# A change to a kernel

A Trainium2 kernel in Tile. Each change is traced through the code before it is run; then its result is given, and at the end why.

## The inputs

From the reference program:

~~~python
D_MODEL = 1024
BATCH = 1
SEQ = 1024
DEPTH = 1
CHUNK = 64
N_LEFT_CHUNKS = 8
HEAD_DIM = 64
N_HEADS_A = 8
N_HEADS_B = 8
WIDTH_A = N_HEADS_A * HEAD_DIM
WIDTH_B = N_HEADS_B * HEAD_DIM
MIX_WIDTH = WIDTH_A + WIDTH_B
MAX_REL = 128
Q_BLOCK = 128
D_FF = 2816
CONV_WIDTH = 3
EPS = 1e-6
NEG_INF = -1e30
kernel_name = "hybrid_chunked_stickbreaking_convffn"
_drawn_inputs = setup_inputs
def setup_inputs(seed: int = 0) -> dict:
    key = jax.random.key(seed)
    ks = jax.random.split(key, 16)
    f32 = jnp.float32
    x = jax.random.normal(ks[0], (BATCH, SEQ, D_MODEL), f32)
    norm1_g = 1.0 + 0.02 * jax.random.normal(ks[1], (DEPTH, D_MODEL), f32)
    w_in = jax.random.normal(ks[2], (DEPTH, D_MODEL, 3 * MIX_WIDTH), f32) * D_MODEL ** -0.5
    rel_bias = 0.1 * jax.random.normal(ks[3], (DEPTH, N_HEADS_A, 2 * MAX_REL + 1), f32)
    norm_a_g = 1.0 + 0.02 * jax.random.normal(ks[4], (DEPTH, WIDTH_A), f32)
    norm_b_g = 1.0 + 0.02 * jax.random.normal(ks[5], (DEPTH, WIDTH_B), f32)
    w_out = jax.random.normal(ks[6], (DEPTH, MIX_WIDTH, D_MODEL), f32) * MIX_WIDTH ** -0.5
    norm2_g = 1.0 + 0.02 * jax.random.normal(ks[7], (DEPTH, D_MODEL), f32)
    w_ffn_in = jax.random.normal(ks[8], (DEPTH, D_MODEL, 2 * D_FF), f32) * D_MODEL ** -0.5
    conv_w = jax.random.normal(ks[9], (DEPTH, CONV_WIDTH, 2 * D_FF), f32) * CONV_WIDTH ** -0.5
    conv_b = 0.01 * jax.random.normal(ks[10], (DEPTH, 2 * D_FF), f32)
    w_ffn_out = jax.random.normal(ks[11], (DEPTH, D_FF, D_MODEL), f32) * D_FF ** -0.5
    final_g = 1.0 + 0.02 * jax.random.normal(ks[12], (D_MODEL,), f32)
    return {"x": x, "norm1_g": norm1_g, "w_in": w_in, "rel_bias": rel_bias,
            "norm_a_g": norm_a_g, "norm_b_g": norm_b_g, "w_out": w_out,
            "norm2_g": norm2_g, "w_ffn_in": w_ffn_in, "conv_w": conv_w,
            "conv_b": conv_b, "w_ffn_out": w_ffn_out, "final_g": final_g}
def setup_inputs(seed=0):
    import zlib
    import numpy as np
    out = dict(_drawn_inputs(seed))
    spreads = {}
    factors = {'norm_a_g': 5.319, 'norm_b_g': 5.129, 'norm2_g': 5.023, 'conv_b': 8.0, 'final_g': 2.887}
    for name, (base, spread) in spreads.items():
        noise = np.random.default_rng([zlib.crc32(name.encode()), seed]).standard_normal(out[name].shape)
        drawn = base * np.exp(spread * noise) if base else spread * noise
        out[name] = __import__('jax').numpy.asarray(drawn.astype(out[name].dtype))
    for name, factor in factors.items():
        out[name] = (out[name] * factor).astype(out[name].dtype)
    return out
~~~

## The kernel

This version passes the check below. Parts that the changes do not touch are left out, as marked.

~~~python
from collections import deque
from contextlib import ExitStack, contextmanager
import concourse.bass as bass
import concourse.tile as tile
from concourse import mybir
from concourse._compat import with_exitstack
from concourse.masks import make_identity, make_lower_triangular
F32 = mybir.dt.float32
F32R = mybir.dt.float32r
BF16 = mybir.dt.bfloat16
AF = mybir.ActivationFunctionType
ALU = mybir.AluOpType
AX = mybir.AxisListType
P = 128
T = 1024
D = 1024
KT = 8
G = 2
GW = 512
# ... lines 20 to 25 left out
POOL_I = (0, 3, 6)
T_SLOTS = {
    "t2": ("s0", "s1", "s2", "s3"), "t3": ("s11", "s6", "h1", "l1"), "t4": ("h2", "l2", "x4", "x5"),
}
CHUNKS = (range(5), range(5, 10))
# ... lines 31 to 40 stand in the diff
EARLY = 2
ROW_STEP = 7
PATIENCE = 4
WARM = 10
TAIL_A = (6, 8, 4)
X2_TAGS = ("h1", "l1", "h2", "l2", "x4", "x5", "h0", "l0")
LATE_W = ("wo6", "wo7")
# ... lines 48 to 50 left out
def r32(ap):
    return ap.bitcast(F32)
@with_exitstack
def tile_hybrid_block(
    ctx: ExitStack,
    tc: tile.TileContext,
    xT: bass.AP,
    x_rows: bass.AP,
    consts: bass.AP,
# ... lines 60 to 65 stand in the diff
    outT: bass.AP,
):
    nc = tc.nc
    V, S, PE, GP = nc.vector, nc.scalar, nc.tensor, nc.gpsimd
    cp = ctx.enter_context(tc.tile_pool(name="cp", bufs=1))
    wp = ctx.enter_context(tc.tile_pool(name="wp", bufs=2))
    ps = ctx.enter_context(tc.tile_pool(name="ps", bufs=2, space=bass.MemoryType.PSUM))
    dp = ctx.enter_context(tc.tile_pool(name="dp", bufs=1, space=bass.MemoryType.DRAM))
    pools = {}
    @contextmanager
    def stage(name):
        with tc.tile_pool(
            name=f"{name}p", bufs=2, space=bass.MemoryType.PSUM, reuse_waits="tile"
        ) as pools["psum"]:
            with tc.tile_pool(name=f"{name}s", bufs=2, reuse_waits="tile") as pools["sbuf"]:
                yield
    def big(name):
        return pools["psum"].tile([P, 2 * GW], F32, tag="big", name=name)
# ... lines 84 to 87 left out
    def pj(name):
        return ps.tile([P, GW], F32, tag="pj", name=name)
# ... lines 90 to 102 left out
        (eng or V).tensor_tensor(out=out, in0=a, in1=r32(b), op=ALU.subtract)
    def split(hi, lo, src, eng=None):
        S.copy(hi, src)
        sub(lo, src, hi, eng)
    def weights(src, name, pool=wp, tags=("wh", "wl"), eng=None, raw=None, lo_eng=None, bufs=None):
        if raw is None:
            raw = wp.tile([P, D], F32, tag="wr", name=f"{name}_r", bufs=1)
        if src is not None:
            (eng or nc.sync).dma_start(raw, src)
        hi = pool.tile([P, D], F32R, tag=tags[0], name=f"{name}_h", bufs=bufs)
        lo = pool.tile([P, D], F32R, tag=tags[1], name=f"{name}_l", bufs=bufs)
        split(hi, lo, raw, lo_eng)
        return hi, lo
    def rows(g):
        return slice(g * GW, (g + 1) * GW)
    def mm3(outs, wh, wl, sl, mh, ml, first, last, groups=(0, 1)):
        for i, (w, t) in enumerate(((wh, mh), (wh, ml), (wl, mh))):
            for o, g in zip(outs, groups):
                PE.matmul(
                    o, w[:, sl], t[:, rows(g)],
                    start=first and i == 0, stop=last and i == 2,
                )
    def cols(k):
        return slice(k * P, (k + 1) * P)
    def root(r, sums, width):
        S.activation(r, sums, AF.Sqrt, bias=eps, scale=1.0 / width)
# ... lines 129 to 140 left out
    def across(ob, rn, c0, c1):
        for c in range(c0, c1):
            PE.transpose(ob[:, cols(c - c0)], rn[:, c : c + 1].to_broadcast([P, P]), ident)
    def spread(rn, c0, c1, rb, name):
        ob = med(f"{name}_rb")[:, : (c1 - c0) * P]
        across(ob, rn, c0, c1)
        S.copy(rb, ob)
    def hpair(k, name, tags=None):
        th, tl = tags or (f"h{k}", f"l{k}")
        return one(th, f"{name}h{k}", F32R), one(tl, f"{name}l{k}", F32R)
    rn1 = one("rn1", "rn1", shape=(P, 8))
    rn2 = one("rn2", "rn2", shape=(P, 8))
    rn3 = one("rn3", "rn3", shape=(P, 8))
    with tc.tile_pool(name="kp", bufs=2) as kp:
        def work(tag, name, dt=F32):
            return pools["sbuf"].tile([P, 2 * GW], dt, tag=tag, name=name)
        def half_work(tag, name, dt=F32, bufs=4):
            return pools["sbuf"].tile([P, GW], dt, tag=tag, name=name, bufs=bufs)
        def slot(k, name, dt=F32):
            return one(f"x{k}", name, dt, pool=cp if k < 8 else kp) if k < 8 else kp.tile(
                [P, T], dt, tag=f"x{k}", name=name, bufs=1
            )
        pe_order = tc.manual_schedule(engines={PE.engine})
# ... lines 164 to 166 left out
        zero = kp.tile([P, 2 * GW], BF16, tag="tmp", name="zero", bufs=3)
        V.memset(zero, 0.0)
        Y = [med("v_y0"), med("v_y1"), pj("v_y2"), pj("v_y3")]
        for n in range(WARM):
            PE.matmul(Y[n % 4], zero[:, :P], zero[:, :GW], start=True, stop=True)
        halves = (slice(0, GW), slice(GW, T))
        lo, hi = halves
        loads_order = tc.manual_schedule(engines={nc.sync.engine})
# ... lines 175 to 180 stand in the diff
        def plus(out, a, b, eng):
            eng.tensor_tensor(out=out, in0=a, in1=b, op=ALU.add)
        def scale_minus(out, a, scale, b):
            V.scalar_tensor_tensor(
                out=out, in0=a, scalar=scale, in1=b, op0=ALU.mult, op1=ALU.subtract
            )
        hh, hl, pre = [], [], []
        for k in range(KT):
# ... lines 189 to 195 stand in the diff
            def area(*tiles):
                return [t[:, r] for t in tiles for r in halves]
            def own(tag, dt=F32R, shape=(P, T)):
                return pools["sbuf"].tile(list(shape), dt, tag=tag, name=f"v_{tag}", bufs=1)
            w_areas = (
                (area(own("r0"), own("r1")), area(own("r2"), own("r3"))),
                tuple(
                    area(*(wp.tile([P, D], F32R, tag=t, name=f"v_{t}{i}") for i in range(2)))
                    for t in ("wh", "wl")
                ),
            )
            t_high = [
                area(*(kp.tile([P, T], F32R, tag="v", name=f"th{n}{i}", bufs=4) for i in range(2)))
                for n in range(2)
            ]
            t_low = area(own("l0"), own("l1"))
            t2_low = area(wp.tile([P, D], F32R, tag="wr", name="t2l", bufs=1)) + [
                kp.tile([P, GW], F32R, tag="eb", name=f"t2l{i}") for i in range(2)
            ]
            row = area(kp.tile([P, D], F32, tag="rb", name="row", bufs=1))
            ms = own("ms", F32, (P, 2 * KT))
            def bring(t, src, r):
# ... lines 218 to 241 left out
            def sums(p, k):
# ... lines 243 to 249 left out
                elif p == 3:
                    minus(w[:, lo], w[:, lo], u[:, lo], V)
                elif p == 4:
                    scale_minus(b[:, lo], b[:, lo], g1(4 + k), b[:, hi])
            def factors(p, k):
                a, b, u, w = xin[k], xin[4 + k], wv[k], wv[4 + k]
                high, low = w_areas[(1, 2, 5, 6, 7, 3, 4).index(p) % 2]
                src_w = {
                    1: u[:, lo], 2: w[:, lo], 5: u[:, hi], 6: u[:, lo], 7: u[:, hi], 3: w[:, lo],
                    4: w[:, hi],
                }[p]
                right = {
                    1: (hh[k][:, lo], hl[k][:, lo], None),
                    2: (hh[4 + k][:, lo], hl[4 + k][:, lo], None),
                    5: (t_high[0][k], t_low[k], a[:, hi]),
                    6: (t_high[1][k], t2_low[k], b[:, hi]),
                    7: (t_high[0][k], t_low[k], a[:, hi]),
                    3: (hh[4 + k][:, hi], hl[4 + k][:, hi], None),
                    4: (t_high[1][k], t_low[k], b[:, lo]),
                }[p]
                return right, (high[k], low[k], src_w)
# ... lines 271 to 288 stand in the diff
                    for j in range(4):
                        S.copy(Y[j], X[j])
                elif p == 2:
                    c11.extend(staged("c11"))
                    for j in range(4):
                        S.copy(c11[j], X[j])
                elif p == 6:
                    for j in range(4):
                        S.copy(u2[j], Y[j])
                elif p == 3:
                    for j in range(4):
                        plus(u2[j], u2[j], X[j], V)
            def give(ts, group, half, src=None):
                for j, t in enumerate(ts):
                    S.activation(
                        t, (src or ts)[j], AF.Copy, scale=rn1[:, 4 * half + j : 4 * half + j + 1]
                    )
                    o = (4 * half + j) * GW
                    nc.sync.dma_start(v_d[group][:P, o : o + GW], t)
                    if o and not group:
                        nc.sync.dma_start(v_d[0][P:, o - GW : o], t[:1, :])
            def extra(n):
                i = n - ROW_STEP
                if 0 <= i < 16:
                    S.activation(row[i % 2], row[i % 2], AF.Square, accum_out=ms[:, i : i + 1])
                    if i < 14:
                        bring_row(i + 2)
# ... lines 316 to 323 stand in the diff
                if steps[n] == (3, 3):
# ... lines 325 to 342 stand in the diff
            def s1(k):
                plus(wv[k][:, hi], wv[k][:, hi], wv[4 + k][:, hi], V)
            def begin(n):
                if n == -1:
                    for i in range(6):
                        parts(*steps[i])
                    for k in range(2):
                        enter(k, hi)
                        minus(xin[k][:, hi], xin[k][:, hi], xin[k][:, lo], V)
                if n == 3:
                    for k in range(2, 4):
                        enter(k, hi)
                        minus(xin[k][:, hi], xin[k][:, hi], xin[k][:, lo], V)
                    for k in range(2):
                        parts(2, 2 + k)
                        t1(2 * k)
                        t1(2 * k + 1)
                        s1(k)
                    for k in range(2):
                        parts(5, k)
                        s1(2 + k)
                if n == 7:
                    for k in range(2):
                        parts(5, 2 + k)
                    for k in range(4):
                        enter(4 + k, hi)
                        if k < 2:
                            sums(6, k)
                    parts(6, 0)
            begin(-1)
            for n, (p, k) in enumerate(steps):
                bank = X if p in (1, 2, 5, 3) else Y
                (th, tl, _), (wh, wl, _) = factors(p, k)
                for j in range(4):
                    for i, (t, w) in enumerate(((th, wh), (tl, wh), (th, wl))):
                        PE.matmul(
                            bank[j], t[:, cols(j)], w, start=p in (1, 5) and k == 0 and i == 0,
                            stop=k == 3 and i == 2, skip_group_check=True,
# ... lines 381 to 383 left out
                begin(n)
                if n >= 8:
                    if n + 6 < len(steps):
                        sums(*steps[n + 6])
# ... lines 388 to 395 stand in the diff
                self.due = 0.0
                self.after = [a for a in after if a]
                self.begun = self.done = False
        class Flow:
            def __init__(self):
                self.now, self.free, self.chains = 0.0, dict.fromkeys("VSGDL", 0.0), []
            def add(self, *ops, after=(), behind=None, slack=0.0):
                c = Chain(ops, self.now + LAG + slack, after, behind, slack)
                self.chains.append(c)
                return c
            def start(self, c):
                if c.behind and not c.behind.begun or not all(a.done for a in c.after):
                    return None
                ready = max([c.t] + [a.t for a in c.after])
                return max([ready] + [self.free[e] for e in c.ops[0][0]]), ready + c.due
            def step(self, limit=float("inf")):
                best = None
                for c in self.chains:
                    t = self.start(c)
                    if t is not None and t[0] <= limit and (best is None or t < best[0]):
# ... lines 416 to 424 left out
                c.t = t + busy + (wait if engines != "D" or not c.ops or c.ops[0][0] != "D" else 0)
# ... lines 426 to 430 left out
            def work(self, us):
                self.now += us
                while self.step(self.now):
                    pass
            def emit(self, *chains):
                for c in chains:
                    while not c.done:
                        if not self.step():
                            raise RuntimeError("a chain waits for what never comes")
# ... lines 440 to 445 left out
        flow = Flow()
        def on_v(n, do, own="V"):
            return own, n / 960 + 0.075, 0.09, do
# ... lines 449 to 452 left out
        def load(kb, do, us=2.2):
            return "D", kb / 260, us, do
        class Ring:
            def __init__(self, n):
                self.users, self.last = deque([None] * n), None
            def chain(self, *ops, after=(), then=(), slack=SLACK):
                head = flow.add(ops[0], after=[self.users[0], *after], behind=self.last)
                rest = flow.add(*ops[1:], after=[head, *then], slack=slack)
                head.due = rest.due = DUE
                self.users.popleft()
                self.users.append(rest)
                self.last = head
                return head, rest
        class Banks:
            def __init__(self, make, wait):
                self.make, self.wait, self.users = make, wait, deque([[], []])
            def free(self):
                return all(c.done and c.t <= flow.now for c in self.users[0])
            def get(self, name):
                self.wait(*self.users.popleft())
                mine = []
                self.users.append(mine)
                return self.make(name), mine
        fs = Ring(3)
        pjs = Banks(pj, flow.need)
# ... lines 478 to 484 stand in the diff
        def load_next(after):
            if w_list:
                src, name = w_list.pop()
                t = {}
                def begin():
                    t["r"] = wp.tile([P, D], F32, tag="wr", name=f"{name}_r", bufs=1)
                    nc.sync.dma_start(t["r"], src)
                w_next[:] = name, t, flow.add(load(512, begin), after=after)
        def fetch(queue=w_ready, pool=wp, tags=("wh", "wl"), bufs=None):
            if not w_next:
                return
            if (w_next[0] in LATE_W) != (queue is w_late):
                w_missed.append(1)
                return
            name, t, loaded = w_next
            w_next.clear()
            def high():
                t["h"] = pool.tile([P, D], F32R, tag=tags[0], name=f"{name}_h", bufs=bufs)
                S.copy(t["h"], t["r"])
            def low():
                t["l"] = pool.tile([P, D], F32R, tag=tags[1], name=f"{name}_l", bufs=bufs)
                sub(t["l"], t["r"], t["h"], V if name == LATE_W[1] else GP)
            rest = on_v(D, low, "VL") if name == LATE_W[1] else on_g(D, low)
            c = flow.add(on_s(D, high), rest, after=[loaded], slack=SLACK)
            c.due = DUE
            queue.append((t, c))
            load_next([c])
        load_next([])
        def take(queue=w_ready):
            t, c = queue.popleft()
# ... lines 515 to 521 stand in the diff
        A, B = slice(0, 64), slice(64, 128)
# ... lines 523 to 539 stand in the diff
                        on_v(GW, lambda: sub(qa[B, r], t["f"][A, :], qa[A, r]), "VL"),
# ... lines 541 to 546 stand in the diff
                    move(r, qb, qa, B, A),
                    low_rows(qb, B, B),
                    low_rows(qa, A, B),
                )
            for g in range(G):
                yield half(g)
        def stack_k(n, outs):
            s = 6 * (n % 2)
            ka, kb = slot(s + 2, f"ka{n}", F32R), slot(s + 3, f"kb{n}", F32R)
            la, lb = slot(s + 4, f"la{n}", F32R), slot(s + 5, f"lb{n}", F32R)
            qk_of[n] += [ka, kb, la, lb]
            def half(g):
                t, r = {}, rows(g)
                project = on_v(GW, lambda: scaled(outs[g], g, 1.0, f"k{n}", t))
                if n == 0:
                    parts = ((ka, la, A, A), (kb, lb, B, B), (ka, la, B, A), (kb, lb, A, B))
                    return fs.chain(project, *[
                        on_s(GW, lambda x=x, h=h, s=s: S.copy(x[h, r], t["f"][s, :]))
                        for x, _, h, s in parts
                    ], *[
                        on_v(GW, lambda x=x, y=y, h=h, s=s: sub(y[h, r], t["f"][s, :], x[h, r]), "VL")
                        for x, y, h, s in parts
                    ])
                head, rest = fs.chain(
                    project,
                    on_g(230, lambda: GP.tensor_copy(ka[:, r], t["f"])),
                    on_v(GW, lambda: sub(la[:, r], t["f"], ka[:, r]), "VL"),
                )
                rest = flow.add(
                    move(r, kb, ka, B, B), move(r, kb, ka, B, A), move(r, lb, la, B, B),
                    move(r, lb, la, B, A), move(r, ka, ka, A, B), move(r, la, la, A, B),
                    after=[rest],
                )
# ... lines 580 to 624 stand in the diff
            mine[g].append(first)
            qk_chains[n].append(rest)
        def load_v(n):
            src = v_d[n // 4].rearrange("p (t n c) -> p t n c", n=4, c=P)[:, :, n % 4, :]
            def whole(name):
                t = kp.tile([P, T], F32, tag="v", name=name, bufs=4)
                return t, t.rearrange("p (t c) -> p t c", c=P)
            if n >= 4:
                v_of[n], o = whole(f"v{n}")
                v_chains[n] = [flow.add(load(512, lambda: nc.sync.dma_start(o, src), 4.0))]
# ... lines 635 to 638 left out
            def bring():
                nc.sync.dma_start(o, src[:P])
                nc.sync.dma_start(nxt, src[1:])
            v_chains[n] = [flow.add(
                load(1024, bring, 5.0),
                on_v(T, lambda: V.tensor_tensor(out=d, in0=v, in1=d, op=ALU.subtract), "VL"),
            )]
        HS = (A, B)
        class BlockB:
# ... lines 648 to 651 left out
            def scores(self, h):
# ... lines 653 to 655 left out
                z, mine = bigs.get(f"z{self.nm}_{h}")
                w = nk * P
                at, parts = {
                    1: (P, ((0, 2 * P, -P),)), 5: (192, ((192, 320, 0), (GW, 320, 320))),
                }.get(nk, (0, ((0, GW, 0), (GW, w - GW, GW)) if nk > 4 else ((0, w, 0),)))
                for o, n, k0 in parts:
                    ks = slice(i * P + k0, i * P + k0 + n)
# ... lines 663 to 683 left out
            def turn(self, h, mate):
# ... lines 685 to 687 left out
                else:
                    self.at[h] = pools["sbuf"].tile(
                        [P, T + P], F32, tag="pt", name=f"t{self.nm}_{h}"
                    )
                for b0 in range(0, self.nk, 4):
                    tp, mine = meds.get(f"tp{self.nm}_{h}_{b0}")
# ... lines 694 to 726 left out
        class BlockA:
# ... lines 728 to 732 left out
            def scores(self, h):
# ... lines 734 to 737 left out
                s, mine = bigs.get(f"s{nm}")
# ... lines 739 to 755 left out
                st = kp.tile([P, 4], F32, tag="st", name=f"st{nm}", bufs=4)
# ... lines 757 to 787 left out
            def turn(self, h):
# ... lines 789 to 796 left out
                for name, c0, parts in turns:
                    tp, mine = meds.get(f"tp{nm}_{name}")
# ... lines 799 to 820 left out
        def flow_totals(sums, name, out, extra=()):
            o, mine = meds.get(f"{name}_ms")
# ... lines 823 to 841 left out
        def flow_spread(rn, g, rb, name):
            ob, mine = meds.get(f"{name}_rb")
# ... lines 844 to 847 left out
        def prepare_b(g):
            r = rows(g)
            for i in range(4, 8):
                if g == 0:
                    yh[i], yl[i] = hpair(i, "y")
                def begin(i=i):
                    for t, x in zip(spill[i - 4], (yh[i], yl[i])):
                        nc.sync.dma_start(r32(x[:, r]), t[:, r])
                yb_chains[i, g] = flow.add(load(512, begin), after=[spilled[i - 4]])
        def out_part(wh, wl, base, d, g, name):
            o, mine = pjs.get(f"{name}_{d}_{g}")
# ... lines 859 to 872 left out
            rb, rb_chains = rb_of[base]
            scaled = flow.add(
# ... lines 875 to 877 left out
            x2_chains[d, g] = flow.add(
                on_v(GW, lambda: V.tensor_tensor(out=x, in0=x, in1=o, op=ALU.add)),
                after=[scaled, x2_chains[d]],
            )
            mine.append(x2_chains[d, g])
            yield 0.68
        def load_x2(d):
            x2[d] = one(X2_TAGS[d], f"x2_{d}")
            x2_chains[d] = flow.add(load(512, lambda: nc.sync.dma_start(x2[d], xT[d])))
        def out_b(dps):
            for dp in dps:
                wh, wl = take()
                ds = (2 * dp, 2 * dp + 1)
                for d in ds:
                    if d not in x2:
                        load_x2(d)
                for g in range(G):
# ... lines 895 to 916 stand in the diff
        flow.drain()
        start.__exit__(None, None, None)
# ... lines 919 to 925 stand in the diff
            yield from out_b(range(EARLY, 4))
        fill = filler()
        done = [0.0]
        def run(amount):
            done[0] -= amount
            while done[0] < 0:
                c = next(fill, None)
                if c is None:
# ... lines 934 to 936 left out
        def ready(*chains):
            for c in chains:
                while not c.done or c.t > flow.now + 0.3:
                    us = next(fill, None)
                    if us is None:
                        break
# ... lines 943 to 954 left out
        spill = [
            [dp.tile([P, T], F32, tag=f"s{n}{i}", name=f"spill{n}_{i}") for i in range(2)]
# ... lines 957 to 960 left out
        def finish_b(n, y):
            gain, parts = c1(C_GY + 4 + n), []
            def half(r):
                t = {}
                def tile_(i):
                    t[i] = kp.tile([P, GW], F32R, tag="tmp", name=f"yb{n}_{i}_{r.start}", bufs=3)
                    return t[i]
                def low():
# ... lines 969 to 972 left out
                def keep(i):
                    return load(256, lambda: nc.sync.dma_start(spill[n][i][:, r], r32(t[i])))
# ... lines 975 to 984 left out
        with stage("b"):
# ... lines 986 to 995 left out
            for b in range(len(items) + 3):
# ... lines 997 to 1011 left out
                if ending:
# ... lines 1013 to 1016 left out
                    yy, mine = meds.get(f"y{pair[0].nm}")
# ... lines 1018 to 1020 left out
                    def copy(y=yb_of[n], yy=yy, i0=i0, i1=i1):
                        V.tensor_copy(
                            y.rearrange("p (c t) -> p c t", t=P)[:, i0 : i1 + 1 : i1 - i0, :],
                            yy[:, : 2 * P].rearrange("p (c t) -> p c t", t=P),
                        )
# ... lines 1026 to 1051 left out
        def collect(p, i, yy, mine):
            r, ops = rows(i // 4), []
            def copy():
                if i % 4 == 1:
                    yq_of[p] = kp.tile([P, GW], F32, tag="sq", name=f"yq{p}_{i}", bufs=1)
                V.tensor_copy(yq_of[p][:, (i % 4 - 1) * P : (i % 4 + 1) * P], yy[:, : 2 * P])
# ... lines 1058 to 1071 left out
            def low():
# ... lines 1073 to 1084 left out
        for b in range(len(blocks) + 2):
# ... lines 1086 to 1118 left out
            for h in range(2):
# ... lines 1120 to 1122 left out
                if ending and h == 0 and ending.i % 2:
# ... lines 1124 to 1127 left out
                    yy, mine = meds.get(f"yy{ending.p}_{ending.i}")
# ... lines 1129 to 1136 left out
        for _ in range(TAIL_A[0]):
            next(fill, None)
        while w_next[0] not in LATE_W:
            next(fill)
        fetch(w_late, kp, ("x8", "x9"), 1)
        for _ in w_missed:
# ... lines 1143 to 1147 left out
        rba = kp.tile([P, T], F32, tag="rb", name="rba", bufs=1)
        for _ in range(TAIL_A[1]):
# ... lines 1150 to 1157 left out
        for _ in fill:
            pass
        while w_next[0] not in LATE_W:
# ... lines 1161 to 1164 left out
        def x2_part(x2, d, r, accs, pool, name, sq=None):
            own = KT - len(accs)
# ... lines 1167 to 1202 left out
            up_w[ct] = [wp.tile([P, D], F32R, tag=t, name=f"up{ct}_{t}") for t in ("wh", "wl")]
# ... lines 1204 to 1208 left out
                at1 = wp.tile([P, 2 * GW], F32, tag="wr", name="n2_at1", bufs=1)
# ... lines 1210 to 1233 left out
    with stage("ffn"):
        fp = pools["sbuf"]
        def at(slot, name, dt=F32):
            pool = wp if slot == "wr" else fp if slot[0] == "s" else cp
            return pool.tile([P, T], dt, tag=slot, name=name, bufs=1)
        def minus(out, a, b, eng):
            eng.tensor_tensor(out=out, in0=a, in1=b, op=ALU.subtract)
        def plus(out, a, b, eng):
            eng.tensor_tensor(out=out, in0=a, in1=b, op=ALU.add)
        def piece(src, name, eng=None):
# ... lines 1244 to 1264 left out
                self.w = [wp.tile([P, D], F32R, tag=t, name=f"up{self.f}{t}") for t in ("wh", "wl")]
# ... lines 1266 to 1322 left out
        def product(o, f, left, what, start=True):
# ... lines 1324 to 1552 left out
        def high(src, name):
# ... lines 1554 to 1557 left out
            else:
                if (n - RING) % 2 == 0:
                    halves_of[0] = [
                        wp.tile([P, D], F32R, tag=t, name=f"{name}{t}") for t in ("wh", "wl")
# ... lines 1562 to 1598 left out
        dn_p, x2n, u2n, bank = {}, [None] * KT, [], {}
# ... lines 1600 to 1618 left out
        ready = iter([(i, p) for _, i, p in entries])
        steps = {}
# ... lines 1621 to 1633 left out
        waiting = []
        def freed(i, p):
            if p < 5:
                free = {5: (1, 0), 6: (3, 2)}.get(i, ())
# ... lines 1638 to 1655 left out
        def last_down(chunk, x2):
# ... lines 1657 to 1663 left out
            def final(c0, c_end):
                sl = slice(c0 * P, c_end * P)
                last = accs[: {3: 1, 6: 2, 8: 4}[c_end]]
# ... lines 1667 to 1671 left out
                rb = fp.tile([P, GW], F32, tag="eb", name=f"n3_{c0}_rbs", bufs=1)[:, :n]
# ... lines 1673 to 1692 left out
            for c0, c_end in LAST:
                sl = slice(c0 * P, c_end * P)
                for d in range(KT):
# ... lines 1696 to 1704 left out
                    last = accs[: {3: 1, 6: 2, 8: 4}[c_end]]
# ... lines 1706 to 1750 left out
        for d, slot in enumerate(("h4", "l4", "h5", "l5", "h6", "l6", "h7", "l7")):
# ... lines 1752 to 1754 left out
        for n, (c, i, p) in enumerate(entries):
            ps_ = CHUNKS[c]
            if p == ps_[0]:
# ... lines 1758 to 1763 left out
                if (c, i) == (0, 2):
                    waiting += [(q, k) for q in range(5, 10) for k in (0, 1)]
                    for pair in early:
                        for slot in pair:
                            load_down(*waiting.pop(0), slot)
# ... lines 1769 to 1798 left out
def _layout(inputs):
    import numpy as np
    def a(name):
        return np.asarray(inputs[name])
    def cols(v):
        return v.reshape(-1, P).T
    def tiles(w):
        k, n = w.shape
# ... lines 1807 to 1812 stand in the diff
    idx = np.clip(np.arange(2 * P)[None, :] - np.arange(P)[:, None], -P, P) + P
    conv_w = a("conv_w")[0]
    consts = np.concatenate(
        [
            cols(a("norm1_g")[0]), cols(a("norm2_g")[0]), cols(a("norm_a_g")[0]),
            cols(a("norm_b_g")[0]), cols(a("final_g")), cols(conv_w[0]), cols(conv_w[1]),
            cols(conv_w[2]), cols(a("conv_b")[0]), np.broadcast_to(rel[:, -1], (P, 8)),
            np.zeros((P, GW), np.float32),
        ],
        axis=1,
    )
    return {
        "xT": a("x")[0, ::-1].T.reshape(KT, P, T),
        "x_rows": a("x")[0, ::-1].reshape(KT, P, D),
        "consts": consts,
# ... lines 1828 to 1833 stand in the diff
    }
def kernel(**inputs):
    import numpy as _np
    import concourse.bacc as _bacc
    from concourse.bass_utils import run_bass_kernel_spmd as _run
    nc = _bacc.Bacc("TRN2", target_bir_lowering=False, num_devices=1)
    arrays, args = {}, []
    for name, v in _layout(inputs).items():
        v = _np.ascontiguousarray(v)
        arrays[f"in_{name}_dram"] = v
        args.append(
            nc.dram_tensor(f"in_{name}_dram", v.shape, mybir.dt.from_np(v.dtype), kind="ExternalInput").ap()
        )
    out = nc.dram_tensor("out_0_dram", (KT, P, T), F32, kind="ExternalOutput").ap()
# ... lines 1848 to 1850 left out
    return _np.ascontiguousarray(r.results[0]["out_0_dram"].reshape(D, T)[:, ::-1].T)[None]
~~~

## The check

Each version is built for the chip and then run in the instruction-level simulator with its race detector on. The run must end, and the outputs must be finite and agree with the reference within bounds. A version can fail by a data race, a semaphore race, a deadlock, NaN or inf, wrong values, a read of memory that it has not written, or a refusal by the build. The simulator fills memory that was never written with NaN and refuses most reads of bytes that still belong to an earlier tile. Tile gives a tile its slot at its first write; tiles of one tag take their slots in the order in which the code first writes them, while other ready work may be reordered; a deadlock over slots is found when the kernel is built.

## Change 1, to the kernel above

~~~diff
--- before.py
+++ after.py
@@ -31,10 +31,10 @@
 LAST = ((0, 3), (3, 6), (6, 8))
 ORDER_B = (7, 0, 6, 1, 5, 2, 4, 3)
 POOL_D = {3: (2,), 6: (6, 7), 8: (2, 4)}
-RATE_B, LEAD_B = 19.0, 8.0
-RATES_A, LEAD_A = (18.0, 22.0, 23.0, 20.0), 6.5
+RATE_B, LEAD_B = 10.5, 8.0
+RATES_A, LEAD_A = (11.0, 12.0, 13.0, 12.0), 6.5
 LAG = 0.25
-START = 8.0
+START = 2.0
 SLACK = 0.6
 DUE = 1.0
 DRAIN = 1.6
@@ -60,6 +60,7 @@
     toep: bass.AP,
     w_in: bass.AP,
     w_v: bass.AP,
+    w_q: bass.AP,
     w_out: bass.AP,
     w_up: bass.AP,
     w_dn: bass.AP,
@@ -175,6 +176,8 @@
         loads_order.__enter__()
         own_order = tc.manual_schedule(engines={V.engine, S.engine, GP.engine})
         own_order.__enter__()
+        t_d = {p: dp.tile([P, 4 * T], F32, tag=f"t{p}", name=f"t_d{p}") for p in (5, 6, 7, 4)}
+        q_d = [dp.tile([P, T], F32, tag=f"q{n}", name=f"q_d{n}") for n in range(8)]
         v_d = [dp.tile([P + 1 - i, 4 * T], F32, tag=f"v{i}", name=f"v_d{i}") for i in range(2)]
         def minus(out, a, b, eng):
             eng.tensor_tensor(out=out, in0=a, in1=b, op=ALU.subtract)
@@ -189,7 +192,7 @@
             a, b = hpair(k, "hT")
             hh.append(a)
             hl.append(b)
-        def all_v():
+        def all_vq():
             xin = [slot(k, f"xin{k}") for k in range(KT)]
             wv = [slot(8 + k, f"wv{k}") for k in range(4)]
             wv += [kp.tile([P, T], F32, tag=f"y{k}", name=f"wv{4 + k}", bufs=1) for k in range(4)]
@@ -271,18 +274,46 @@
             def parts(p, k):
                 if p in (1, 2):
                     enter(k + 4 * (p == 2), lo)
-                for h, l, src in factors(p, k)[::-1]:
-                    if src is not None:
-                        split(h, l, src)
+                right, left = factors(p, k)
+                split(*left)
+                if right[2] is not None:
+                    split(*right)
+                    for i in range(2):
+                        o = (2 * k + i) * GW
+                        nc.sync.dma_start(t_d[p][:, o : o + GW], r32(right[i]))
             first, second = (big(f"v_x{i}") for i in range(2))
             X = area(first, second)
             steps = [(p, k) for p in (1, 2, 5, 6, 7, 3, 4) for k in range(4)]
+            def q_area(p, k):
+                high, low = w_areas[(2, 5, 6, 7, 3, 4, 1).index(p) % 2 if p != 1 else 1]
+                return high[k], low[k]
+            def q_sums(p, k):
+                u, w = wq[k], wq[4 + k]
+                if p == 5:
+                    plus(u[:, hi], u[:, hi], w[:, hi], V)
+                elif p == 6:
+                    minus(u[:, lo], u[:, hi], u[:, lo], V)
+                elif p == 7:
+                    minus(u[:, hi], u[:, lo], w[:, hi], V)
+                elif p == 3:
+                    minus(w[:, lo], w[:, lo], u[:, lo], V)
+            def q_parts(p, k):
+                u, w = wq[k], wq[4 + k]
+                split(*q_area(p, k), {
+                    1: u[:, lo], 2: w[:, lo], 5: u[:, hi], 6: u[:, lo], 7: u[:, hi], 3: w[:, lo],
+                    4: w[:, hi],
+                }[p])
+            def bring_t(p):
+                for k in range(4):
+                    for i, t in enumerate(factors(p, k)[0][:2]):
+                        o = (2 * k + i) * GW
+                        nc.sync.dma_start(r32(t), t_d[p][:, o : o + GW])
             def staged(name):
                 return [
                     kp.tile([P, GW], F32, tag="tmp", name=f"{name}{j}", bufs=3) if j < 3 else own("c", F32, (P, GW))
                     for j in range(4)
                 ]
-            raw0 = []
+            wq = []
             c11, u2, m5 = [], [t[:, lo] for t in xin[:4]], [t[:, hi] for t in xin[:4]]
             def behind(p):
                 if p == 1:
@@ -316,8 +347,6 @@
                 if steps[n] == (7, 2):
                     for j in range(4):
                         S.copy(m5[j], X[j])
-                    raw0.append(wp.tile([P, D], F32, tag="wr", name="raw0_0", bufs=1))
-                    nc.sync.dma_start(raw0[0], w_in[12])
                 if steps[n] == (3, 0):
                     for j in range(4):
                         plus(m5[j], m5[j], Y[j], V)
@@ -325,18 +354,19 @@
                     both = ms.rearrange("p (t h) -> p t h", h=2)
                     plus(rn1, both[:, :, 0], both[:, :, 1], V)
                     root(rn1, rn1, D)
-                    raw0.append(kp.tile([P, D], F32, tag="rb", name="raw0_1", bufs=1))
-                    nc.sync.dma_start(raw0[1], w_in[16])
                     give(c11, 0, 0)
-                if steps[n] == (4, 0):
-                    pre.append(weights(None, "qk00", raw=raw0[0]))
                 if steps[n] == (4, 1):
                     give(m5, 1, 1)
                     give(u2, 0, 1)
-                if steps[n] == (4, 2):
-                    pre.append(weights(None, "qk01", raw=raw0[1]))
                 if steps[n] == (4, 3):
                     give(staged("c21"), 1, 0, Y)
+                for t in range(KT):
+                    if n == 18 + t - t // 4:
+                        wq.append(
+                            slot(8 + t, f"wq{t}") if t < 4 else
+                            kp.tile([P, T], F32, tag=f"y{t - 4}", name=f"wq{t}", bufs=1)
+                        )
+                        nc.sync.dma_start(wq[t], w_q[t])
             def t1(k):
                 a = xin[k]
                 S.activation(a[:, hi], a[:, hi], AF.Copy, scale=g1(k))
@@ -388,8 +418,75 @@
                     for i in range(13 if n == 8 else n + 4, min(n + 4 + 1, len(steps))):
                         parts(*steps[i])
                 extra(n)
+                if n + 4 >= len(steps):
+                    q_parts(*steps[n + 4 - len(steps)])
+            uq = [slot(4 + j, f"uq{j}") for j in range(4)]
+            u2, m5 = ([t[:, r] for t in uq] for r in halves)
+            c11 = staged("cq11")
+            out = []
+            def keep(ts, group, half):
+                for j, t in enumerate(ts):
+                    nc.sync.dma_start(q_d[4 * group + j][:, rows(half)], t)
+            for n, (p, k) in enumerate(steps):
+                bank = X if p in (1, 2, 5, 3) else Y
+                (th, tl, _), (wh, wl) = factors(p, k)[0], q_area(p, k)
+                for j in range(4):
+                    for i, (w, t) in enumerate(((wh, th), (wh, tl), (wl, th))):
+                        PE.matmul(
+                            bank[j], w[:, cols(j)], t, start=p in (1, 5) and k == 0 and i == 0,
+                            stop=k == 3 and i == 2, skip_group_check=True,
+                        )
+                if k == 3:
+                    if p == 1:
+                        for j in range(4):
+                            S.copy(Y[j], X[j])
+                    elif p == 2:
+                        for j in range(4):
+                            S.copy(c11[j], X[j])
+                        keep(c11, 0, 0)
+                    elif p == 6:
+                        for j in range(4):
+                            S.copy(u2[j], Y[j])
+                    elif p == 3:
+                        for j in range(4):
+                            plus(u2[j], u2[j], X[j], V)
+                        keep(u2, 0, 1)
+                if n + 6 < len(steps):
+                    q_sums(*steps[n + 6])
+                if n + 4 < len(steps):
+                    q_parts(*steps[n + 4])
+                if n == 0:
+                    bring_t(5)
+                    bring_t(6)
+                if (p, k) == (6, 0):
+                    bring_t(7)
+                if (p, k) == (3, 0):
+                    bring_t(4)
+                    for j in range(4):
+                        plus(m5[j], m5[j], Y[j], V)
+                    keep(m5, 1, 1)
+                if (p, k) == (7, 2):
+                    for j in range(4):
+                        S.copy(m5[j], X[j])
+                    raw = wp.tile([P, D], F32, tag="wr", name="raw0", bufs=1)
+                    nc.sync.dma_start(raw, w_in[16])
+                if (p, k) == (4, 0):
+                    h, l = own("r0"), own("r1")
+                    split(h, l, raw)
+                    pre.append((h, l))
+                if (p, k) == (4, 1):
+                    out.append(kp.tile([P, T], F32, tag="rb", name="rb1", bufs=1))
+                    for c in range(2):
+                        across(X[c], rn1, 4 * c, 4 * c + 4)
+                        S.copy(out[0][:, rows(c)], X[c])
+                if (p, k) == (4, 3):
+                    c21 = staged("cq21")
+                    for j in range(4):
+                        S.copy(c21[j], Y[j])
+                    keep(c21, 1, 0)
+            return out[0]
         S.preload_act_table_set("sqrt_and_others")
-        all_v()
+        rb1 = all_vq()
         class Chain:
             def __init__(self, ops, t, after, behind, slack):
                 self.ops, self.t, self.behind, self.slack = list(ops), t, behind, slack
@@ -478,7 +575,7 @@
         w_list = []
         for n in range(1, 8):
             ct = 12 + n if n < 4 else n - 4
-            w_list += [(w_in[ct], f"q{n}"), (w_in[ct + 4], f"k{n}")]
+            w_list.append((w_in[ct + 4], f"k{n}"))
         w_list += [(w_out[d], f"wo{d}") for d in (0, 1, 2, 3, 6, 4, 5, 7)]
         w_list.reverse()
         w_ready, w_late, w_next, w_missed = deque(), deque(), [], []
@@ -515,7 +612,8 @@
             flow.need(c)
             return t["h"], t["l"]
         def scaled(o, g, scale, name, t):
-            t["f"] = kp.tile([P, GW], F32, tag="tmp", name=f"{name}_f{g}", bufs=3)
+            if "f" not in t:
+                t["f"] = kp.tile([P, GW], F32, tag="tmp", name=f"{name}_f{g}", bufs=3)
             V.scalar_tensor_tensor(
                 out=t["f"], in0=o, scalar=scale, in1=rb1[:, rows(g)], op0=ALU.mult, op1=ALU.mult
             )
@@ -523,17 +621,22 @@
         qk_of, v_of, qk_chains, v_chains = {}, {}, {}, {}
         def move(t, x, y, a, b):
             return load(128, lambda: nc.sync.dma_start(r32(x[b, t]), r32(y[a, t])))
-        def stack_q(n, outs):
+        def stack_q(n):
             s = 6 * (n % 2)
             qa, qb = slot(s, f"qa{n}", F32R), slot(s + 1, f"qb{n}", F32R)
             qk_of[n] = [qa, qb]
             def half(g):
                 t, r = {}, rows(g)
-                project = on_v(GW, lambda: scaled(outs[g], g, 0.125, f"q{n}", t))
+                def begin():
+                    t["f"] = kp.tile([P, GW], F32, tag="tmp", name=f"q{n}_f{g}", bufs=3)
+                    nc.sync.dma_start(t["f"], q_d[n][:, r])
+                bring = load(256, begin)
+                project = on_v(GW, lambda: scaled(t["f"], g, 0.125, f"q{n}", t), "VL")
                 def low_rows(x, a, b):
                     return load(128, lambda: nc.sync.dma_start(r32(x[b, r]), t["f"][a, :]))
                 if n == 0:
                     return fs.chain(
+                        bring,
                         project,
                         on_s(GW, lambda: S.copy(qa[A, r], t["f"][A, :])),
                         on_s(GW, lambda: S.copy(qb[B, r], t["f"][B, :])),
@@ -541,6 +644,7 @@
                         on_v(GW, lambda: sub(qb[A, r], t["f"][B, :], qb[B, r]), "VL"),
                     )
                 return fs.chain(
+                    bring,
                     project,
                     on_s(GW, lambda: S.copy(qa[:, r], t["f"])),
                     on_v(GW, lambda: sub(t["f"].bitcast(F32R), t["f"], qa[:, r]), "VL"),
@@ -580,45 +684,48 @@
                 return head, rest
             for g in range(G):
                 yield half(g)
-        def project_qk(n):
+        def project_k(n):
             qk_chains[n] = []
-            for what, stack in (("q", stack_q), ("k", stack_k)):
-                wh, wl = take()
-                outs, mine = [None] * G, [None] * G
-                st = stack(n, outs)
-                steps = [(g, k) for g in range(G) for k in range(KT)]
-                if n == 7 and what == "k":
-                    steps = [(g, k) for ks in ((4, 5, 6, 7), (1,), (0, 2, 3)) for g in range(G) for k in ks]
-                count, ready = [0] * G, 0
-                for i, (g, k) in enumerate(steps):
-                    if n == 7 and what == "k" and i in (8, 10):
-                        if i == 10:
-                            load_x2(0)
-                            load_x2(1)
-                        prepare_b(i // 10)
-                    if not count[g]:
-                        for _ in range(PATIENCE):
-                            if pjs.free():
-                                break
-                            yield None
-                        outs[g], mine[g] = pjs.get(f"{what}{n}_p{g}")
-                    count[g] += 1
-                    last = count[g] == KT
-                    mm3(outs[g : g + 1], wh, wl, cols(k), hh[k], hl[k], count[g] == 1, last, (g,))
-                    flow.work(0.68)
-                    if i == len(steps) - 1:
-                        fetch()
-                    ready += last
-                    while ready and at["qk"] >= n - 2:
-                        stacked(n, st, mine, ready, count)
-                        ready -= 1
-                    yield 0.68
-                while ready:
-                    if at["qk"] >= n - 2:
-                        stacked(n, st, mine, ready, count)
-                        ready -= 1
-                    else:
+            wh, wl = take()
+            outs, mine = [None] * G, [None] * G
+            st, queries = stack_k(n, outs), stack_q(n)
+            steps = [(g, k) for g in range(G) for k in range(KT)]
+            if n == 7:
+                steps = [(g, k) for ks in ((4, 5, 6, 7), (1,), (0, 2, 3)) for g in range(G) for k in ks]
+            count, ready = [0] * G, 0
+            for i, (g, k) in enumerate(steps):
+                if at["qk"] >= n - 2:
+                    qk_chains[n] += [rest for _, rest in queries]
+                if n == 7 and i in (8, 10):
+                    if i == 10:
+                        load_x2(0)
+                        load_x2(1)
+                    prepare_b(i // 10)
+                if not count[g]:
+                    for _ in range(PATIENCE):
+                        if pjs.free():
+                            break
                         yield None
+                    outs[g], mine[g] = pjs.get(f"k{n}_p{g}")
+                count[g] += 1
+                last = count[g] == KT
+                mm3(outs[g : g + 1], wh, wl, cols(k), hh[k], hl[k], count[g] == 1, last, (g,))
+                flow.work(0.68)
+                if i == len(steps) - 1:
+                    fetch()
+                ready += last
+                while ready and at["qk"] >= n - 2:
+                    qk_chains[n] += [rest for _, rest in queries]
+                    stacked(n, st, mine, ready, count)
+                    ready -= 1
+                yield 0.68
+            while ready:
+                if at["qk"] >= n - 2:
+                    qk_chains[n] += [rest for _, rest in queries]
+                    stacked(n, st, mine, ready, count)
+                    ready -= 1
+                else:
+                    yield None
         def stacked(n, st, mine, ready, count):
             g = sum(c == KT for c in count) - ready
             first, rest = next(st)
@@ -895,22 +1002,16 @@
                     for d in ds:
                         yield from out_part(wh, wl, 4, d, g, "pb")
                 fetch()
-        rb1 = kp.tile([P, T], F32, tag="rb", name="rb1", bufs=1)
         flow.free.update(V=START, S=START)
-        qk_chains[0] = []
-        for what, stack in (("q", stack_q), ("k", stack_k)):
-            outs = [(big if what == "q" else pj)(f"{what}0_p{g}")[:, :GW] for g in range(G)]
-            st = stack(0, outs)
-            w = pre["qk".index(what)]
-            for g in range(G):
-                for k in range(KT):
-                    mm3(outs[g : g + 1], *w, cols(k), hh[k], hl[k], k == 0, k == KT - 1, (g,))
-                    flow.work(0.68)
-                    if what == "q" and g == 0 and k in (5, 7):
-                        c = k // 2 - 2
-                        spread(rn1, 4 * c, 4 * c + 4, rb1[:, rows(c)], f"n1_{c}")
-                qk_chains[0].append(next(st)[1])
-            fetch()
+        outs = [pj(f"k0_p{g}") for g in range(G)]
+        qk_chains[0] = [rest for _, rest in stack_q(0)]
+        st = stack_k(0, outs)
+        for g in range(G):
+            for k in range(KT):
+                mm3(outs[g : g + 1], *pre[0], cols(k), hh[k], hl[k], k == 0, k == KT - 1, (g,))
+                flow.work(0.68)
+            qk_chains[0].append(next(st)[1])
+        fetch()
         S.preload_act_table_set("sigmoid_and_others")
         for n in range(2):
             load_v(n)
@@ -919,7 +1020,7 @@
         at = {"qk": -1, "av": -1}
         def filler():
             for n in range(1, 8):
-                yield from project_qk(n)
+                yield from project_k(n)
             yield from out_b(range(EARLY))
             while at["qk"] < 6:
                 yield None
@@ -1807,6 +1908,7 @@
         return w.reshape(k // P, P, n // P, P).transpose(2, 1, 0, 3).reshape(n // P, P, k)
     w_in = a("w_in")[0]
     w_v = np.concatenate([w_in[:, 2560:3072], w_in[:, 1024:1536]], axis=1)
+    w_q = np.concatenate([w_in[:, 1536:2048], w_in[:, :512]], axis=1)
     w_out = a("w_out")[0].reshape(2, 4, P, 4, 2 * P)[::-1].transpose(0, 3, 2, 1, 4).reshape(8, P, D)
     w_v = w_v.reshape(8, P, D)
     rel = a("rel_bias")[0]
@@ -1828,6 +1930,7 @@
         "toep": rel[:, idx].transpose(1, 0, 2),
         "w_in": tiles(w_in),
         "w_v": w_v,
+        "w_q": w_q.reshape(8, P, D),
         "w_out": w_out,
         "w_up": tiles(a("w_ffn_in")[0]),
         "w_dn": a("w_ffn_out")[0].reshape(NF, P, D),
~~~

### Trace

1. Hunks in order.
- Constants: `RATE_B`, `RATES_A`, `START`.
- Signature: `w_q` between `w_v` and `w_out`.
- DRAM tiles `t_d` (tags t5, t6, t7, t4, each [128, 4096]) and `q_d` (q0..q7).
- `parts`: left split first, then right split plus two DMAs into `t_d[p]`. New helpers `q_area`, `q_sums`, `q_parts`, `bring_t`.
- `extra`: both raw loads and `pre` splits removed; eight `wq` loads on tags x8..x11 and y0..y3.
- A second product loop over banks X and Y, writing `q_d`, `pre` (tags r0, r1) and `rb1` (tag rb).
- `w_list` without q entries. `scaled` and `stack_q` read q from `q_d`.
- `project_k` replaces `project_qk`; the opening k0 projection; `_layout` adds `w_q`.

2. Layout. `w_q` joins columns 1536:2048 and 0:512. The old q tiles were `ct = 12 + n` for n<4 and `n - 4` after, which are the same columns. `reshape(8, P, D)` gives contraction tile t, as `w_v` does. The dict order (w_v, w_q, w_out) equals the signature order.

3. `t_d` bounds: `o = (2 * k + i) * GW` runs from 0 to 3584, ending at 4096. `right[2]` is non-None for p=5,6,7,4, exactly the keys of `t_d`. Every saved pair is written before the `bring_t` that reads it, through a pool tile, so Tile orders the DRAM read after the write. `r32` on both sides keeps a DMA cast from arising, and no cast is wanted on the sync queue.

4. Are the `wq` slots taken while `wv` is still read? The loads come at n=18,19,20,21,21,22,23,24. For wv[0..3], the last printed reader is `sums(3,k)` at n=14+k, so at most 17. For wv[4+k], the last is the (4,k) split of `w[:, hi]` at n=20+k. wq[4] comes at n=21, wq[7] at n=24, and `extra(n)` follows `parts` in the iteration. `q_parts(1,0)` at n=24 indexes wq[4]; the list then has eight entries. No overlap in issue order, and Tile adds the waits.

5. Weight areas. v uses area 1 for p=3 (index 5) and area 0 for p=4. `q_area` gives p=1 area 1, 2→0, 5→1, 6→0, 7→1, 3→0, 4→1. q (1,k) is written at v n=24+k, after v (3,k) read it at 20+k. q (2,k) is written at q n=k, after v's p=4. Later ones are four steps ahead with eight steps per area, so each rewrite comes after its old matmuls in program order.

6. Do `q_sums` keep each operand long enough? (5,k) runs at n=2+k, making u hi = B12+B22; its split is at n=4+k. (6,k) at n=6+k makes u lo = S2, after the (1,k) split. (7,k) at n=10+k makes u hi = S2−B22 = B12−B11, after the p=5 split. (3,k) at n=14+k makes w lo = B21−S2, after the (2,k) split at n=k. w hi stays B22 for p=4. These are Winograd's sums with S3 negated. The t factor for p=7 must carry the matching sign; v's line for it is left out. The printed p=3 line of v agrees.

7. Right operands. `bring_t(5)` and `bring_t(6)` at n=0 overwrite `t_high[0]`, `t_low`, `t_high[1]`, `t2_low`, whose last v readers (p=7, p=4, p=6) are earlier. `bring_t(7)` at n=12 follows p=5's matmuls at 8..11. `bring_t(4)` at n=20 rewrites `t_high[1]` (p=6 ended at 15) and `t_low` (p=7 ended at 19). All hold.

8. PSUM walk. p=1 starts X=M1, copied to Y. p=2 gives X=M1+M2, copied to c11. p=5 restarts X=M5. p=6 adds to Y, and u2 copies Y at n=15. p=7 adds to Y from n=16. m5 copies X at n=18, before p=3 adds to X at n=20. m5 adds Y at n=20, u2 adds X at n=23, and p=4 adds to Y from 24.
The p=6 matmul accumulates onto ScalarE data in Y. The Trainium skill's PSUM page says such writes leave the bits alone and that accumulation happens where a matmul left the bit set. v's p=4 wrote all 512 columns of Y, and no start cleared those banks since. The seed is therefore added.
Destinations (0,0), (0,1), (1,1), (1,0) are those of v's `give`. With w stationary the output is features by tokens, which `q_d[4 * group + j][:, rows(half)]` matches.

9. `across(X[c], ...)` at (4,1), n=25: X was last read by `plus(u2, ...)` at n=23, and p=4 uses only Y. rb1 reuses tag rb after `row`, whose last use is n=22 of v. `rn1` comes from v (3,3). Good.

10. `raw` on tag wr at q n=18: t2l's last matmul is at n=15. `pre` takes r0 and r1 at n=24; area 0's last reader is p=3 at n=23. w_in[16] is k0's tile. uq takes x4..x7 after xin[4+k]'s last split. tmp: cq11 is first written at n=7, cq21 at n=27, within three tmp slots plus c. Everything is issued in program order on sync, V, S and PE.

11. Chains. `qk_of[n] = [qa, qb]` must precede `qk_of[n] += ...`. In `project_k` the `queries` generator is exhausted before `stacked` calls `next(st)`, under the same gate; for n=0 `stack_q(0)` is listed before the k loop. A second exhaustion adds nothing, so four chains result, as before. `bring` is the ring head and allocates `t["f"]`; `scaled` then finds "f" and works in place, elementwise on one address. Ring order and tmp first-write order stay equal.

12. Does dropping q7's gate let `prepare_b` run early? Formerly k7 followed q7's `at["qk"] >= 5`. Now it follows k6's `>= 4`. Heads 0..3 are stage b; `spilled` is filled by `finish_b`, whose last calls and the place that sets `at` are left out. Index 4 belongs to the A heads, whose block loop stands after stage b, so the entries should exist. The tiles h4..l7 are rewritten only after i=7, and h1, l1 after i=9, when their k7 matmuls are issued.

13. Weight prefetch count. Fetch calls are now 1+7+4=12: seven k, wo0, wo1, wo2, wo3, then dp 3's call, which misses if wo6 is still next: at most one miss instead of two. `for _ in w_missed` has a left-out body, but `while w_next[0] not in LATE_W` later appears written to cover a remaining one (wo5). After dp 2's fetch, `w_next` is wo6, so `next(fill)` in the first while is reached before exhaustion.

14. Space: new SBUF tiles all reuse existing tags and sizes; growth is only in DRAM.

15. Weighing: no printed line yields a fault. The residual risk is the hidden prefetch tail and the earlier k7 under the new rates. The riskiest new access is the reload of t operands over live tiles, closed by `if (p, k) == (6, 0):` and `if (p, k) == (3, 0):`, which stand after their last readers. A pass is forecast.

Verdict before the run: it passes the check (chance of passing: 77 in 100).

### Result

The version passed the check.

## Why change 1 passed

A near version deadlocked:

~~~text
DeadlockException: Deadlock detected!
Tile uq0_1_870 (needed by I-1200, InstTensorCopy from kernel.py::469) is waiting for a slot of tag 'x4' of pool 'cp' (bufs=1); all of that tag's slots are held by uq0_0_866.
If the tiles on a line above must be live at the same time, raise bufs= for their tag or give some of them another tag.
  line 1950, in kernel: with tile.TileContext(nc, schedule_with_timeline_sim=True) as tc:
~~~

From that version to this one:

~~~diff
--- before.py
+++ after.py
@@ -421,5 +421,6 @@
                 if n + 4 >= len(steps):
                     q_parts(*steps[n + 4 - len(steps)])
-            u2, m5 = ([t[:, r] for t in (slot(4 + j, f"uq{j}_{i}") for j in range(4))] for i, r in enumerate(halves))
+            uq = [slot(4 + j, f"uq{j}") for j in range(4)]
+            u2, m5 = ([t[:, r] for t in uq] for r in halves)
             c11 = staged("cq11")
             out = []
~~~

The easiest place to break is the storage of `u2` and `m5` in the second product. `u2[0]` is first written by `S.copy(u2[j], Y[j])` at (6,3), n=15. It stays needed until `plus(u2[j], u2[j], X[j], V)` and `keep(u2, 0, 1)` at (3,3), n=23. `m5[0]` is written in between, by `S.copy(m5[j], X[j])` at (7,2), n=18.

Here `uq = [slot(4 + j, f"uq{j}") for j in range(4)]` makes one [128, 1024] tile per tag, and `u2, m5 = ([t[:, r] for t in uq] for r in halves)` takes its two halves, so both results live in one slot.

The near version built a fresh tile for each half, `f"uq{j}_{i}"`, on tags whose pool `cp` has `bufs=1`. The message says `uq0_1`, needed by I-1200, waits for tag `x4`, held by `uq0_0`. I-1200 is likely the n=18 copy. It cannot be deferred: p=3 adds into X from n=20, so those matmuls must follow it, and the `plus` that `uq0_0` still awaits needs p=3's sum. That closes the cycle.

The deciding rule comes from the text of the check and the message: a slot is given at a tile's first write, and with one buffer the older tile must be finished first.

The trace in hindsight. The result agrees with steps 8 and 10, which come nearest: step 8 walks the `u2` and `m5` writes at n=15, 18, 20 and 23, and step 10 places `uq` on x4..x7. Neither says that, on the same tags with one buffer, both halves must share one tile because their lives overlap, so the riskiest allocation was accepted without its reason. Step 15 instead ranks the `bring_t` reloads first; no run shown tests that ranking. Step 10 gives one number wrongly: `t2_low` takes only k=0 and k=1 from the tile `t2l` on tag wr (k=2 and k=3 lie on tag eb), so that tile's last matmul is at n=13, not 15; the slip is harmless, since `raw` comes at n=18. Step 6 left the sign of p=7's factor open, step 12 the order of `spilled` and `at`, and step 13 the body under `for _ in w_missed`, all on left-out lines; the pass settles these for this build and the simulator only. Behaviour on a chip is not run.

To carry over. When two results with overlapping lives are placed on the same tag with one buffer, check that they are halves of one tile, and trace whether the second's first write must precede the first's last read.
